# A change to a kernel

A Trainium2 kernel in raw Bass. Each change is traced through the code before it is run; then its result is given, and at the end why.

## The inputs

From the reference program:

~~~python
D_MODEL = 1024
BATCH = 1
SEQ = 256
DEPTH = 2
D_MIX = D_MODEL
HEAD_DIM = 64
RET_HEADS = 4
RET_WIDTH = RET_HEADS * HEAD_DIM
RET_CHUNK = 128
ROPE_BASE = 10000.0
NSA_HEADS = 8
NSA_KV_HEADS = 2
NSA_GROUP = NSA_HEADS // NSA_KV_HEADS
NSA_WIDTH = NSA_HEADS * HEAD_DIM
NSA_KV_WIDTH = NSA_KV_HEADS * HEAD_DIM
CMP_LEN = 32
CMP_STRIDE = 16
SEL_LEN = 64
N_SELECT = 16
WINDOW = 512
NSA_QBLOCK = 64
N_BRANCH = 3
FORCE_SCORE = 1.0e4
LRU_WIDTH = D_MIX - RET_WIDTH - NSA_WIDTH
LRU_BLOCKS = 4
LRU_BLOCK_DIM = LRU_WIDTH // LRU_BLOCKS
CONV_WIDTH = 4
LRU_C = 8.0
DEEPNORM_ALPHA = (2.0 * DEPTH) ** 0.25
DEEPNORM_BETA = (8.0 * DEPTH) ** -0.25
LN_EPS = 1e-5
IN_SIZES = (RET_WIDTH,) * 4 + (NSA_WIDTH,) + (NSA_KV_WIDTH,) * 6 + (NSA_WIDTH, NSA_HEADS * N_BRANCH, LRU_WIDTH, LRU_WIDTH)
D_IN = sum(IN_SIZES)
IN_SPLIT_POINTS = tuple(int(v) for v in np.cumsum(IN_SIZES)[:-1])
N_MIXERS = 2
DSW_GROUPS = ((128, 1), (512, 4), (2048, 16))
DSW_N_GROUPS = len(DSW_GROUPS)
def setup_inputs(seed=0):
    out = dict(first_inputs(seed))
    for name, value in second_inputs(seed + 1).items():
        if name != "x":
            out[name + "_2"] = value
    return out
def setup_inputs(seed=0):
    import zlib
    import numpy as np
    out = dict(_drawn_inputs(seed))
    spreads = {}
    factors = {'nsa_cmp_pos': 4.6,
     'lru_conv_b': 4.727,
     'lru_b_a': 8.0,
     'lru_b_x': 8.0,
     'norm_mix_2': 6.167,
     'norm_ffn_2': 3.516,
     'a_q_gain_2': 8.0,
     'a_k_gain_2': 8.0,
     'b_q_gain_2': 8.0,
     'b_k_gain_2': 8.0}
    for name, (base, spread) in spreads.items():
        noise = np.random.default_rng([zlib.crc32(name.encode()), seed]).standard_normal(out[name].shape)
        drawn = base * np.exp(spread * noise) if base else spread * noise
        out[name] = __import__('jax').numpy.asarray(drawn.astype(out[name].dtype))
    for name, factor in factors.items():
        out[name] = (out[name] * factor).astype(out[name].dtype)
    return out
~~~

## The kernel

This version passes the check below. Parts that the changes do not touch are left out, as marked.

~~~python
import math
from contextlib import ExitStack
import numpy as np
import concourse.bass as bass
from concourse import mybir
S = 256
TT = S // 128
D = 1024
KD = D // 128
HD = 64
LAYERS = 2
D_IN = 3352
# ... lines 13 to 25 left out
    half = HD // 2
# ... lines 27 to 70 left out
def build(nc, dram, out):
# ... lines 72 to 78 left out
    FIRST = {}
    def add_blocks(name, w, row0, rows, col_list, form, use):
        FIRST.setdefault(name, len(BLOCKS))
        for c0, n in col_list:
            BLOCKS.append(dict(w=w, row0=row0, kts=rows // 128, c0=c0, n=n, form=form, use=use,
                               first=True, last=True, act0=0, name=name))
# ... lines 85 to 93 left out
    def add_ffn(l):
        add_blocks(f"up{l}", dram["ffn_w1_2"][l], 0, D, [(512 * i, 512) for i in range(8)], "feat", "relu2")
        FIRST[f"down{l}"] = len(BLOCKS)
        for c in range(2):
            for k in range(4):
                BLOCKS.append(dict(w=dram["ffn_w2_2"][l], row0=k * D, kts=8, c0=512 * c, n=512, form="tok",
                                   use="residual", first=k == 0, last=k == 3, act0=8 * k, name=f"down{l}"))
    add_blocks("dsw", dram["a_w_qkv_2"][0], 0, D, [(512 * i, 512) for i in range(6)], "tok", "qk")
    add_blocks("dsw", dram["a_w_qkv_2"][0], 0, D, [(512 * i, 512) for i in range(6, 9)], "tok", "proj")
    add_blocks("dswo", dram["a_w_o_2"][0], 0, 512, [(0, 512), (512, 512)], "tok", "residual")
# ... lines 104 to 110 left out
    CHUNKS = [(b, j) for b in range(NB) for j in range(BLOCKS[b]["kts"] // 4)]
    CHUNK0 = [sum(x["kts"] // 4 for x in BLOCKS[:b]) for b in range(NB + 1)]
    RAW = 3
    RING = 4
# ... lines 115 to 122 left out
    PAIRED = [FIRST["out0"], FIRST["in1"], FIRST["out1"], FIRST["dsw"]]
# ... lines 124 to 129 left out
    def freed(b, half):
        before = sum(d["last"] for d in BLOCKS[:b])
        return before - bank(b, half) + half + 1 if paired(b) else before + 1
# ... lines 133 to 139 left out
    UNIT0 = [0, 16, 32, 40]
# ... lines 141 to 155 left out
    with ctx:
# ... lines 157 to 260 left out
        ps_mid = ctx.enter_context(nc.psum_tensor("ps_mid", [128, 2560], F))
        ps23, ps4, ps5, ps6 = ps_mid[:, 0:1024], ps_mid[:, 1024:1536], ps_mid[:, 1536:2048], ps_mid[:, 2048:2560]
        ps7 = ctx.enter_context(nc.psum_tensor("ps7", [128, 512], F))
        pair_bank = [ps6, ps7]
        nsa_bank = [ps4, ps5, ps23[:, 0:512], ps23[:, 512:1024], ps6, ps7]
        act_bank = [ps4, ps5, ps23[:, 0:512], ps23[:, 512:1024]]
# ... lines 267 to 273 left out
        acc_ready = sem("acc_ready")
        acc_free = [sem("acc_free0"), sem("acc_free1")]
# ... lines 276 to 324 left out
        ttr_done = sem("ttr_done")
# ... lines 326 to 367 left out
            return [qkv[:, :, c0 + step * j:c0 + step * j + 128] for j in range(2)], spread_columns(c0, step)
        def spread_columns(c0, step):
            v = qkv[:, 0:1, c0:c0 + 1]
            return bass.AP(v.tensor, v.offset, [v.ap[0], [step, 2], [4608, 2], [1, 128]])
        def nsa_weights(u):
            return nsa_P[:, u % 4, :] if u % 4 < 2 else y[:, u % 4 - 2, 256:640]
        def nsa_gate(i):
            return proj[:, i, COL["ng"]:COL["ng"] + 512]
        def dil_scores(e):
            return ps_mid[:, 1280 * e:1280 * e + 768], ps_mid[:, 1280 * e + 768:1280 * e + 1152]
        NEEDS = {"in0": X0, "out0": Y0, "in1": X1, "out1": Y1, "dsw": DSW_U, "dswo": DSW_Y,
                 "up0": FFN0_U, "moba": MOBA_U, "mobao": MOBA_Y, "up1": FFN1_U}
        def bank_of(a, i):
            return act_bank[i]
        def qk_block(b):
            if BLOCKS[b]["name"] == "dsw":
                i = b - FIRST["dsw"]
                return i, sq[i]
# ... lines 386 to 391 stand in the diff
        def stage_plan(ph, p):
            return [(ps5[:, S * c:S * c + S], [0], c) for c in range(2)]
        USED_BY = ["in0", "out0", "in1", "out1", "dsw", "dswo", "up0", "moba", "mobao", "up1"]
        last_block = {}
        for b, d in enumerate(BLOCKS):
            last_block[d["name"]] = b
        def blocks(name):
            return range(FIRST[name], last_block[name] + 1)
        def free_count(b):
            return sum(d["last"] for d in BLOCKS[:b])
        BIAS_BLOCK = 0
        HEAD_ACTS = {0: 0, 1: 1, 4: 2, 5: 3}
        Y_TILES = [0, 3, 1, 2]
        Y_ORDER = [0, 1, 6, 7, 2, 3, 4, 5]
        def tiles(b, half):
            return Y_ORDER if BLOCKS[b]["use"] == "deepnorm" and half == 0 else list(range(BLOCKS[b]["kts"]))
        def stage_count(ph, p, i):
            n = len(stage_plan(ph, p))
# ... lines 410 to 438 left out
        def _(sp):
# ... lines 440 to 458 left out
            for half in range(2):
                sp.wait_ge(acc_free[half], free_count(NB) - 1)
            sp.dma_start(rows[:, :, 0:512], x[:, :, 0:512]).then_inc(out_done, 16)
            for half in range(2):
                sp.wait_ge(acc_free[half], free_count(NB))
# ... lines 464 to 466 left out
        def _(pool):
# ... lines 468 to 470 left out
            def compression_operands(l):
# ... lines 472 to 482 left out
                if l == 0:
                    b = FIRST[f"in{l}"] + 1
                    for half in range(2):
                        pool.wait_ge(acc_free[half], free_count(b) + 1)
# ... lines 487 to 497 left out
            with nc.allow_non_contiguous_dma(reason="vectors of one element per partition"):
# ... lines 499 to 507 left out
                for half in range(2):
                    pool.wait_ge(acc_free[half], free_count(FIRST["in0"] + 3))
# ... lines 510 to 518 left out
                for u in range(DSW_HEADS + MOBA_HEADS):
                    g = UNIT0[2] + u
                    if u < 4:
                        for half in range(2):
                            pool.wait_ge(acc_free[half], freed(FIRST["dsw"] + 4, half))
                        pool.wait_ge(vec_out, 32)
                        pool.wait_ge(x_new, TT * LAYERS)
                    elif DSW_HEADS <= u < DSW_HEADS + 4:
                        for half in range(2):
                            pool.wait_ge(acc_free[half], free_count(FIRST["moba"]))
                    else:
                        pool.wait_ge(ttr_done, g - 4 + 1)
# ... lines 531 to 539 left out
        def _(pe):
            def operand(b, half, k):
                name = BLOCKS[b]["name"]
                if name.startswith("down") and half == 0:
                    pe.wait_ge(hl_done, HIDDEN0[int(name[-1])] + (BLOCKS[b]["act0"] + k) // 2 + 1)
                elif name in ("in1", "dsw") and b == FIRST[name]:
                    pe.wait_ge(at_lo, ACT0[NEEDS[name]] + 2 * half + k // 4 + 1)
                elif name in ("out0", "out1") and b == FIRST[name] and half == 0:
                    pe.wait_ge(at_lo, ACT0[NEEDS[name]] + Y_ORDER.index(k) // 2 + 1)
                elif b == FIRST[name] and half == 0:
                    a = NEEDS[name]
                    pe.wait_ge(at_lo, min(ACT0[a] + LRU_CHUNK[a] + k // 2 + 1, ACT0[a + 1]))
            def token_steps(b, half, ks):
                d = BLOCKS[b]
                n = d["n"]
                hidden = d["name"].startswith("down")
                o = sums(b, half)[:, 0:n]
                order = tiles(b, half)
                for k in ks:
                    c = CHUNK0[b] + k // 4
# ... lines 560 to 566 stand in the diff
                    elif half == 0 and k == [t for t in order if t // 4 == k // 4][0]:
                        pe.wait_ge(w_lo_done, split_count(c))
                    if b in (FIRST["dswo"], FIRST["mobao"]):
                        pe.wait_ge(pair_lo, 4 * (d["name"] == "mobao") + k + 1)
                    elif k % 2 == 0:
                        operand(b, half, k)
                    if hidden:
                        ah = h_hi[:, d["act0"] + k, 128 * half:128 * half + 128]
                        al = h_lo[:, d["act0"] + k, 128 * half:128 * half + 128]
                    elif d["name"] == "mobao" and k < 4:
                        hi, at_h, lo, at_l = block_operand(k)
                        ah = hi[:, at_h, 128 * half:128 * half + 128]
                        al = lo[:, at_l, 128 * half:128 * half + 128]
                    elif d["use"] == "deepnorm":
                        ah, al = mixed_operand(k, half)
                    else:
                        ah = act_hi[:, k, 128 * half:128 * half + 128]
                        al = act_lo[:, k, 128 * half:128 * half + 128]
                    wh, wl = w_hi[:, c % RING, k % 4, 0:n], w_lo[:, c % RING, k % 4, 0:n]
                    pe.matmul(o, ah, wh, start=first, stop=False)
# ... lines 587 to 590 left out
                    elif half == 1 and k % 4 == 3:
                        mm.then_inc(w_used, 1)
                    yield
            def tokens(b, half, ks):
                for _ in token_steps(b, half, ks):
                    pass
            def feature_steps(b, j):
# ... lines 598 to 600 left out
                for f in range(4):
                    if j == 0 and f % 2 == 0:
                        pe.wait_ge(acc_free[f // 2], freed(b, f // 2) - (2 if b == FIRST["up1"] else 1))
                    o = ps[f // 2][:, (f % 2) * S:(f % 2) * S + S]
                    cols = slice(128 * f, 128 * f + 128)
                    for k in range(4 * j, 4 * j + 4):
# ... lines 607 to 616 left out
                        if k == 4 * j + 3:
                            if j == 1 and f % 2 == 1:
                                mm.then_inc(acc_ready, 1)
                            elif j == 0 and f == 3:
# ... lines 621 to 633 left out
            def part(b, j, halfway=None):
                if BLOCKS[b]["form"] == "feat":
                    features(b, j, halfway)
                    return
                ks = range(4 * j, 4 * j + 4) if BLOCKS[b]["kts"] == 8 else range(2 * j, 2 * j + 2)
                tokens(b, 0, ks)
                if halfway:
                    halfway()
                tokens(b, 1, ks)
            def pair(b, midway, at, k, halves=(0, 1)):
                for half in halves:
                    for i in range(2):
                        tokens(b + i, half, range(k))
                        if (half, i) == at:
                            midway()
                        tokens(b + i, half, range(k, 8))
            def gemms(name, count=None, halfway=None, after={}):
                for i, b in enumerate(blocks(name)[:count]):
                    if b == 0:
                        first_block()
                        continue
                    if paired(b):
                        if i == 0:
                            pair(b, lambda: normalized_acts((name == "dsw") * 1, 1), (0, 1), 4)
                        continue
                    for j in range(2):
                        part(b, j, halfway=halfway if i == j == 0 else None)
                        if (i, j) in after:
                            after[i, j]()
            def first_block():
                transpose_acts(X0, x, KD, (0, 1))
                warm_up(3)
                for k in range(4):
                    if k == 2:
                        transpose_acts(X0, x, KD, (2, 3))
                    for half in range(2):
                        tokens(0, half, (k,))
                for half in range(2):
                    tokens(0, half, range(4, 8))
                bias_vectors()
            def bias_vectors():
                pe.wait_ge(hot_in, 16)
                pe.wait_ge(relb_in, 16)
                pe.wait_ge(relb_one, 1)
                for k in range(4):
                    cols = slice(8 * k, 8 * k + 8) if k < 3 else slice(0, 16)
                    o = (ps23[:, 0:512], ps23[:, 512:1024], ps6, ps7)[k]
                    mm = pe.matmul(o[0:8 if k < 3 else 16, 0:384], relb[:, cols], hot[0:33, k, :], start=True, stop=True)
                mm.then_inc(vec_ps, 1)
            def residual_acts(name, part):
                if name == "mobao" and part:
                    pe.wait_ge(acc_free[1], free_count(last_block[name]) + 1)
                for t in range(TT):
                    pe.wait_ge(acc_free[t], free_count(last_block[name]) + part)
                    for i in (2 * part, 2 * part + 1):
                        for k in (0, 1):
                            mm = pe.transpose(act_bank[i][:, 128 * (2 * k + t):128 * (2 * k + t) + 128],
                                              x[:, t, 128 * (2 * i + k):128 * (2 * i + k) + 128], ident[:, :])
                        if t == TT - 1:
                            mm.then_inc(at_ps, 1)
            def normalized_acts(l, t):
                pe.wait_ge(ln_norm, TT * l + t + 1)
                for k in range(KD):
                    mm = pe.transpose(act_bank[2 * t + k // 4][:, 128 * (k % 4):128 * (k % 4) + 128],
                                      x[:, t, 128 * k:128 * k + 128], ident[:, :])
                    if k % 4 == 3:
                        mm.then_inc(at_ps, 1)
            def transpose_acts(a, src, kts, chunks=None):
                for i in range(kts // 2) if chunks is None else chunks:
                    if a == X0 and i % 2 == 0:
                        pe.wait_ge(x_in[i // 2], 16)
# ... lines 705 to 715 left out
            def retention_transposes(l):
                pe.wait_ge(rot_done, l + 1)
                pe.wait_ge(lru_th, l + 1)
                for c in range(2):
                    for q in range(4):
                        p, t = q // 2, q % 2
                        mm = pe.transpose((ps7, ps5)[c][:, 128 * q:128 * q + 128],
                                          rot[:, t, 256 * c + 128 * p:256 * c + 128 * p + 128], ident[:, :])
                    mm.then_inc(stg_ps, 1)
            def retention_scores(l, heads):
                pe.wait_ge(stg_a, STG0[l] // 2 + 4)
                pe.wait_ge(stg_d, STG0[l] // 2 + 4)
                for h in heads:
# ... lines 729 to 731 left out
                    o = (ps7, ps5)[h % 2]
# ... lines 733 to 746 left out
            def nsa_pair_scores(l, p):
# ... lines 748 to 751 left out
                else:
                    pe.wait_ge(ttr_done, UNIT0[l] + 2 * p)
# ... lines 754 to 764 left out
            def nsa_weight_transposes(l, u):
                pe.wait_ge(p_scaled, UNIT0[l] + u + 1)
                if u:
                    nsa_emptied(l, u - 1)
                for i, at in enumerate((S, 0, 128)):
                    mm = pe.transpose(ps4[:, 128 * i:128 * i + 128], nsa_weights(u)[:, at:at + 128], ident[:, :])
# ... lines 771 to 816 left out
            def dil_pair_scores(p):
# ... lines 818 to 820 left out
                else:
                    pe.wait_ge(ttr_done, UNIT0[2] + 2 * p)
# ... lines 823 to 839 left out
            def dil_transposes(u, g):
                if g:
                    part_emptied(u, g - 1)
                else:
                    pe.wait_ge(p_scaled, UNIT0[2] + u + 1)
                    if u >= 2:
                        part_emptied(u - 2, 2)
                for i, at in enumerate((768 + 128 * g, S * g, S * g + 128)):
                    mm = pe.transpose(t_bank(2, u, g)[:, 128 * i:128 * i + 128], dil_P[:, u % 4, at:at + 128], ident[:, :])
                mm.then_inc(t_ready, 1)
            def dil_output(p, g):
                if g == 0 and p:
                    pe.wait_ge(pair_lo, p)
                o = ps7[:, S * (p % 2):S * (p % 2) + S]
                for e in range(2):
                    part_emptied(2 * p + e, g)
                pt = [dil_PT[:, (2 * g + e) % 6, :] for e in range(2)]
                v = lambda e, t: qkv[:, t, 512 * (6 + g) + 64 * (2 * p + e):512 * (6 + g) + 64 * (2 * p + e) + 64]
                for e in range(2):
                    pe.matmul(o[64 * e:64 * e + 64, :], v(e, 0), pt[e][:, 0:S], start=g == 0, stop=False)
                for e in range(2):
                    mm = pe.matmul(o[64 * e:64 * e + 64, 128:S], v(e, 1), pt[e][:, S:384], start=False, stop=g == 2)
# ... lines 862 to 868 stand in the diff
                            yield from chunk_steps(b, j)
                rest = dense()
                def ahead(count):
                    for _ in range(count):
                        next(rest)
                ahead(21)
                for i in range(2):
                    for n in range(6):
                        fold(i, n)
                        ahead(1)
                dil_pair_scores(0)
                ahead(8)
                dil_pair_scores(1)
# ... lines 882 to 903 stand in the diff
                    pe.wait_ge(ttr_done, UNIT0[3] + 2 * p)
                q = [stage[64 * e:64 * e + 64, p % 2, 0, :] for e in range(2)]
                k = [stage[64 * e:64 * e + 64, p % 2, 1, :] for e in range(2)]
                for e in range(2):
                    pe.matmul(ps23[:, 512 * e:512 * e + S], q[e][:, 128:256], k[e][:, :], start=True, stop=True)
                for e in range(2):
                    mm = pe.matmul(ps23[:, 512 * e + S:512 * e + 384], q[e][:, 0:128], k[e][:, 0:128], start=True, stop=True)
                mm.then_inc(s_ready, 2)
            def emptied(u):
                engine, n = emptied_by(3, u, 0)
                pe.wait_ge({"a": pt_a, "d": pt_d}[engine], n)
            def block_transposes(u):
                pe.wait_ge(p_scaled, UNIT0[3] + u + 1)
                if u:
                    emptied(u - 1)
                for i, at in enumerate((S, 0, 128)):
                    mm = pe.transpose(t_bank(3, u, 0)[:, 128 * i:128 * i + 128], block_P[:, u % 4, at:at + 128], ident[:, :])
                mm.then_inc(t_ready, 1)
            def block_output(p):
                pe.wait_ge(pair_lo, 4 + max(p - 1, 0))
                if p % 4 == 0:
                    for half in range(2):
                        pe.wait_ge(acc_free[half], freed(FIRST["moba"] + 2 + 3 * (p // 4), half))
# ... lines 927 to 935 left out
            def block_attention():
# ... lines 937 to 952 left out
                part(f + 2, 0)
                tokens(f + 2, 0, range(4, 8))
                tokens(f + 2, 1, range(4, 6))
                stage_pair(3, 0)
                tokens(f + 2, 1, range(6, 8))
# ... lines 958 to 978 left out
                for half in range(2):
                    tokens(o, half, (6,))
                tokens(o + 1, 0, (4, 5))
                for half in range(2):
                    tokens(o, half, (7,))
                tokens(o + 1, 0, (6, 7))
                tokens(o + 1, 1, (4,))
                residual_acts("mobao", 0)
                tokens(o + 1, 1, (5, 6, 7))
            def nsa_transposes(l, chunks, before):
                for half in range(2):
                    pe.wait_ge(acc_free[half], free_count(FIRST[f"in{l}"] + before))
# ... lines 991 to 1038 left out
            def lru_gates(l):
# ... lines 1040 to 1042 left out
                for i in range(2):
                    for c in range(2):
                        mm = pe.matmul((ps7, ps5)[i][:, S * c:S * c + S], gate_w[:, l, i, c, :], lru_w[:, 0, c, :], start=True, stop=True)
                mm.then_inc(lru_z, 1)
            def hybrid(l):
                gemms(f"in{l}", 2)
                f, o = FIRST[f"in{l}"], FIRST[f"out{l}"]
                part(f + 2, 0)
                nsa_transposes(l, (0, 1), 2)
                part(f + 2, 1)
# ... lines 1053 to 1082 left out
                        if u // 2 + 2 < 8:
                            nsa_pair_scores(l, u // 2 + 2)
                    if u in late:
                        late[u]()
                for _ in rest:
                    pass
                tokens(o, 0, (2, 3))
                tokens(o + 1, 0, (2, 3, 6, 7))
                for i in range(2):
                    tokens(o + i, 0, (4, 5))
                pair(o, lambda: normalized_acts(l, 0), (1, 1), 1, [1])
            def warm_up(count):
                for _ in range(count):
                    pe.matmul(ps7[:, 0:128], still, still, start=True, stop=True)
            still = st.rearrange("p a n -> p (a n)")
            pe.wait_ge(st_zero, 1)
            warm_up(8)
            pe.wait_ge(ident_in, 16)
            for l in range(LAYERS):
# ... lines 1102 to 1108 stand in the diff
            block_attention()
            gemms("up1", halfway=lambda: residual_acts("mobao", 1))
            gemms("down1")
        @block.scalar
        def _(act):
            def split_hi(c):
                b, j = CHUNKS[c]
                n = BLOCKS[b]["n"]
                act.wait_ge(w_arrived[c % RAW], arrived(c))
                if c >= RING:
                    was, part = CHUNKS[c - RING]
                    if part < BLOCKS[was]["kts"] // 4 - 1:
                        act.wait_ge(w_used, used(c - RING))
                    else:
                        act.wait_ge(acc_ready, ready(was, 1))
                act.activation(w_hi[:, c % RING, :, 0:n], w_raw[:, c % RAW, :, 0:n], ACT.Copy).then_inc(w_hi_done, 1)
            def hidden_hi(g):
                act.wait_ge(h_done, g + 1)
                k = (2 * (g % 16))
                act.activation(h_hi[:, k:k + 2, :].rearrange("p k n -> p (k n)"), y[:, 1, 512 * (g % 2):512 * (g % 2) + 512], ACT.Copy).then_inc(hh_done, 1)
            def take(b, half):
                d = BLOCKS[b]
                n = d["n"]
                if not d["last"] or d["use"] in ("deepnorm", "residual"):
                    return
                act.wait_ge(acc_ready, ready(b, half))
                at = bank(b, half)
                if d["name"] in ("dsw", "moba") and d["use"] == "proj":
                    act.wait_ge(rstd_done, 1 if d["name"] == "dsw" else 3)
                if d["use"] == "proj":
                    dst = proj if d["name"].startswith("in") else qkv
                    act.activation(dst[:, half, d["c0"]:d["c0"] + n], ps[at][:, 0:n], ACT.Copy,
                                   scale=1.0 if dst is proj else rstd[:, 0, half:half + 1]).then_inc(acc_free[at], 1)
                if d["use"] == "window":
                    act.activation(proj[:, half, d["c0"]:d["c0"] + 256], ps[at][:, 0:256], ACT.Copy)
                    act.activation(gate_c[:, half, :], ps[at][:, 256:280], ACT.Tanh, scale=0.5).then_inc(acc_free[at], 1)
                if d["use"] == "gate":
                    act.activation(nsa_gate(half), ps[at][:, :], ACT.Tanh, scale=0.5).then_inc(tanh_done, 1)
                if d["use"] == "qk":
                    i, squares = qk_block(b)
                    if i >= 8:
                        act.wait_ge(qk_norm, i - 1)
                    elif i == 2:
                        act.wait_ge(x_new, TT * LAYERS)
                    act.activation(qkv[:, half, d["c0"]:d["c0"] + n], ps[at][:, :], ACT.Copy)
                    act.activation(squares[:, half, :], ps[at][:, :], ACT.Square).then_inc(acc_free[at], 1)
                if d["use"] == "lru":
                    act.activation(lru_T[:, 2 * half:2 * half + 2, :].rearrange("p c n -> p (c n)"), ps[at][:, :], ACT.Copy).then_inc(acc_free[at], 1)
                if d["use"] == "relu2":
                    l = int(d["name"][-1])
                    g = HIDDEN0[l] + 2 * (b - FIRST[d["name"]]) + half
                    if g >= 2:
                        act.wait_ge(h_done, g - 1)
                    act.activation(y[:, 0, 512 * (g % 2):512 * (g % 2) + 512], ps[at][:, :], ACT.Relu).then_inc(acc_free[at], 1)
            def after_half(b, half, also=None):
# ... lines 1164 to 1166 left out
                elif half == 0:
# ... lines 1168 to 1181 left out
            def after_pair(b, begin=None):
                if b != FIRST["in1"] and b != FIRST["dsw"]:
# ... lines 1184 to 1196 left out
            def gemms(name, count=None, begin=None, also={}):
                for i, b in enumerate(blocks(name)[:count]):
                    if paired(b):
                        if i == 0:
                            after_pair(b, begin)
                        continue
                    for half in range(2):
                        after_half(b, half, also.get((i, half)))
                    if b == BIAS_BLOCK:
                        bias_vectors()
# ... lines 1207 to 1213 left out
            def acts_hi(a, kts, gain=None, chunks=None, free=True):
                if a and free:
                    act.wait_ge(acc_ready, 2 * last_block[USED_BY[a - 1]] + 2)
# ... lines 1217 to 1247 left out
            def units(ph, n, hooks={}, start=None, front={}):
# ... lines 1249 to 1259 left out
                def softmax(u):
                    gu = UNIT0[ph] + u
                    act.wait_ge(ttr_done, gu + 1)
# ... lines 1263 to 1274 left out
                if start == "first":
# ... lines 1276 to 1305 left out
            def dil_high(p):
                act.wait_ge(pair_ps, p + 1)
                act.activation(act_hi[:, p, :], ps7[:, S * (p % 2):S * (p % 2) + S], ACT.Copy).then_inc(pair_hi, 1)
            def dilated():
                f = FIRST["dsw"]
# ... lines 1311 to 1314 left out
                                       scale=qk_gain[:, 0:1]).then_inc(fold_a, 1)
                def softmax(u):
                    gu = UNIT0[2] + u
                    act.wait_ge(ttr_done, gu + 1)
                    p, m, dn = dil_P[:, u % 4, :], ttr[:, u % 4, :], den[:, gu % 16, :]
                    act.activation(p[:, 0:768], p[:, 0:768], ACT.Exp, bias=m[:, 1:2], scale=-1.0, accum_out=dn[:, 1:2])
                    act.activation(p[:, 768:1152], p[:, 768:1152], ACT.Exp, bias=m[:, 0:1], scale=-1.0,
                                   accum_out=dn[:, 0:1]).then_inc(p_ready, 1)
                def transposed(u, g):
                    act.wait_ge(t_ready, PCH0[2] + 6 * (u // 2) + 2 * g + u % 2 + 1)
                    act.activation(dil_PT[:, 2 * g + u % 2, :], t_bank(2, u, g)[:, 0:384], ACT.Copy).then_inc(pt_a, 1)
                after_half(f + 6, 0)
                after_half(f + 6, 1)
                folds(0)
                splits(f + 7, 0)
                folds(1)
                take(f + 7, 0)
                take(f + 7, 1)
                splits(f + 7, 1)
# ... lines 1334 to 1341 stand in the diff
                    transposed(a, 0)
                    if p:
                        dil_high(p - 1)
                    else:
                        softmax(3)
                    if p == 1:
                        softmax(4)
                    transposed(a, 1)
                    if p == 1:
                        softmax(5)
                    if p == 2:
                        softmax(6)
                    transposed(a, 2)
                    if p in (1, 2):
# ... lines 1356 to 1363 stand in the diff
                    act.wait_ge(acc_ready, 2 * last_block["moba"] + 2)
                hi, at, _, _ = block_operand(p)
                act.activation(hi[:, at, :], pair_bank[p % 2][:, 0:S], ACT.Copy).then_inc(pair_hi, 1)
            def block_attention():
                f = FIRST["moba"]
                after_half(f + 2, 0)
                units(3, MOBA_HEADS, start="stage")
                take(f + 2, 1)
                units(3, MOBA_HEADS, start="both")
                units(3, MOBA_HEADS, start="next")
                units(3, MOBA_HEADS, start="second pair")
                splits(f + 2, 1)
                take(f + 3, 0)
                def hook7():
                    take(f + 5, 0)
                    splits(f + 4, 1)
                units(3, MOBA_HEADS, {0: lambda: splits(f + 3, 0), 1: lambda: splits(f + 3, 1), 2: lambda: splits(f + 4, 0), 3: lambda: (take(f + 4, 0), take(f + 4, 1)), 5: lambda: splits(f + 4, 1), 6: lambda: splits(f + 5, 0), 8: lambda: take(f + 5, 0), 9: lambda: splits(f + 5, 1),
                                       14: lambda: splits(f + 6, 0)},
# ... lines 1382 to 1391 left out
            def hybrid(l):
                gemms(f"in{l}", 2)
# ... lines 1394 to 1404 left out
                def retention_gate():
                    for half in range(2):
                        act.wait_ge(acc_free[half], free_count(b + 4))
# ... lines 1408 to 1452 left out
            def mixed_hi(l, i):
# ... lines 1454 to 1456 left out
                else:
                    act.wait_ge(y_ready, 2 * l + i)
                    act.wait_ge(acc_ready, 2 * last_block[f"in{l}"] + 2)
# ... lines 1460 to 1462 left out
            def lru_gates(l):
                act.wait_ge(lru_z, l + 1)
                for i in range(2):
                    for c in range(2):
                        act.activation(lru_w[:, 1 + i, c, :], (ps7, ps5)[i][:, S * c:S * c + S], ACT.Tanh,
# ... lines 1468 to 1481 left out
            def square_sums(i):
                if i:
                    for half in range(2):
                        act.wait_ge(acc_free[half], free_count(FIRST[("", "up0", "moba", "up1")[i]]))
# ... lines 1486 to 1502 left out
            for l in range(LAYERS):
                hybrid(l)
                for t in range(TT):
                    splits(FIRST[f"out{l}"] + t, 0)
                    splits(FIRST[f"out{l}"] + t, 1)
                    if t:
                        take(FIRST[("in1", "dsw")[l]], 0)
                    normalized_scaled(l, t)
            gemms("dsw", 6, begin=lambda: square_sums(0))
            dilated()
            gemms("dswo", also={(1, 0): lambda: acts_hi(FFN0_U, KD, 2, (0, 1), False)})
            gemms("up0", also={(0, 0): lambda: residual_rest(FFN0_U, 2, 1)})
            gemms("down0", also={(7, 0): lambda: acts_hi(MOBA_U, KD, 1, (0, 1), False)})
            gemms("moba", 2, also={(0, 0): lambda: residual_rest(MOBA_U, 1, 2)})
# ... lines 1517 to 1522 left out
            gemms("up1", also={(0, 0): lambda: residual_rest(FFN1_U, 3, 3)})
            gemms("down1")
        @block.vector
        def _(dve):
# ... lines 1527 to 1566 left out
            def take(b, half):
                d = BLOCKS[b]
                n = d["n"]
                if not d["last"]:
                    return
                at = bank(b, half)
                if d["use"] in ("deepnorm", "residual"):
                    dve.wait_ge(acc_ready, ready(b, half))
                    r = x[:, half, d["c0"]:d["c0"] + n]
                    if d["use"] == "deepnorm":
                        dve.scalar_tensor_tensor(out=r, in0=r, scalar=ALPHA, in1=ps[at][:, 0:n],
                                                 op0=ALU.mult, op1=ALU.add).then_inc(acc_free[at], 1)
                    else:
                        w = rstd[:, 1, half:half + 1] if d["name"].startswith("down") else 1.0
                        dve.scalar_tensor_tensor(out=r, in0=sums(b, half)[:, 0:n], scalar=w, in1=r,
                                                 op0=ALU.mult, op1=ALU.add).then_inc(acc_free[at], 1)
                if d["use"] == "gate":
                    dve.wait_ge(tanh_done, 3 * int(d["name"][-1]) + half + 2)
                    dve.scalar_tensor_tensor(out=nsa_gate(half), in0=nsa_gate(half), scalar=1.0, in1=ps[at][:, :],
                                             op0=ALU.add, op1=ALU.mult).then_inc(acc_free[at], 1)
                if d["name"] == "moba" and d["use"] == "qk" and half == 1:
                    key = b - 1 in (FIRST["moba"], FIRST["moba"] + 3)
                    for t in range(TT):
                        dve.wait_ge(acc_free[bank(b, t)], freed(b, t))
                    done(dve.tensor_reduce(out=block_st[:, 5, 16 * key:16 * key + 16],
                                           in_=qk_block(b)[1].rearrange("p t (h d) -> p (t h) d", d=HD), axis=AX, op=ALU.add))
                    if key:
                        block_roots()
                        if b == FIRST["moba"] + 1:
                            block_norms(b)
                elif d["use"] == "qk" and half == 1:
                    for t in range(TT):
                        dve.wait_ge(acc_free[bank(b, t)], freed(b, t))
                    done(dve.tensor_reduce(out=st[:, 5, 0:16], in_=qk_block(b)[1].rearrange("p t (h d) -> p (t h) d", d=HD), axis=AX, op=ALU.add))
                    heads = [spread(rstd[:, i, 0:1], [(1, 2), (0, 8)]) for i in range(2)]
                    done(dve.tensor_tensor(st[:, 5, 0:16], st[:, 5, 0:16], heads[1], ALU.mult))
                    rsqrt(st[:, 5, 0:16], 1.0 / HD, 1e-6, st[:, 6, 0:16])
                    done(dve.tensor_tensor(st[:, 6, 0:16], st[:, 6, 0:16], heads[0], ALU.mult))
                    v = qkv[:, :, d["c0"]:d["c0"] + 512].rearrange("p t (h d) -> p t h d", d=HD)
                    dve.tensor_tensor(v, v, spread(st[:, 6, 0:1], [(8, 2), (1, 8), (0, HD)]), ALU.mult).then_inc(qk_norm, 1)
                if d["use"] == "relu2":
                    l = int(d["name"][-1])
                    g = HIDDEN0[l] + 2 * (b - FIRST[d["name"]]) + half
                    dve.wait_ge(acc_free[at], freed(b, half))
                    r = y[:, 0, 512 * (g % 2):512 * (g % 2) + 512]
                    dve.tensor_tensor(y[:, 1, 512 * (g % 2):512 * (g % 2) + 512], r, r, ALU.mult).then_inc(h_done, 1)
# ... lines 1613 to 1629 left out
            def after_half(b, half, also=None):
# ... lines 1631 to 1633 left out
                elif half == 0:
# ... lines 1635 to 1663 left out
            def gemms(name, count=None, begin=None, also={}):
                for i, b in enumerate(blocks(name)[:count]):
                    if paired(b):
                        if i == 0:
                            after_pair(b, begin)
                        continue
                    if name == "dsw":
                        splits(b, 0)
                        take(b - 1, 1)
                        splits(b, 1)
                        continue
                    for half in range(2):
                        after_half(b, half, also.get((i, half)))
# ... lines 1677 to 1716 left out
            def rotate():
                half = HD // 2
                def part(v, c0, e):
                    base = v[:, :, c0 + half * e:c0 + half * e + 1]
                    return spread(base, [(v.ap[1][0], 2), (HD, 8), (1, half)])
                for e in range(2):
                    cos, sin = [spread(rope[:, i, 0, 0:1], [(half, 2), (0, 8), (1, half)]) for i in range(2)]
                    dve.tensor_tensor(part(rot, 0, e), part(proj, COL["rq"], e), cos, ALU.mult)
                    done(dve.tensor_tensor(part(rot_b, 0, e), part(proj, COL["rq"], 1 - e), sin, ALU.mult))
                for e in range(2):
                    ins = dve.tensor_tensor(part(rot, 0, e), part(rot, 0, e), part(rot_b, 0, e), (ALU.subtract, ALU.add)[e])
                ins.then_inc(rot_done, 1)
            def units(ph, n, hooks={}, start=None):
# ... lines 1730 to 1741 left out
                def logits(u):
                    gu = UNIT0[ph] + u
# ... lines 1744 to 1755 left out
                    dve.tensor_tensor_reduce(out=weights(u)[:, S:384], in0=s0, in1=m0, scale=-1.0, scalar=3.0e38,
                                             op0=ALU.add, op1=ALU.min, accum_out=ttr[:, u % 4, 0:1]).then_inc(ttr_done, 1)
                def scaled(u):
                    gu = UNIT0[ph] + u
# ... lines 1760 to 1764 left out
                def gated_pair(u):
                    gu = UNIT0[ph] + u
# ... lines 1767 to 1781 left out
                if start == "first":
# ... lines 1783 to 1817 left out
            def gated_output(l, i):
                dve.wait_ge(acc_free[i], freed(FIRST[f"in{l}"] + 6, i))
# ... lines 1820 to 1827 left out
            def dilated():
                f = FIRST["dsw"]
# ... lines 1830 to 1833 left out
                def logits(u):
                    gu = UNIT0[2] + u
# ... lines 1836 to 1844 left out
                    ins.then_inc(ttr_done, 1)
                def scaled(u):
                    gu = UNIT0[2] + u
# ... lines 1848 to 1916 left out
            def decay_scores(l, h):
                dve.wait_ge(rs_ps, RET_HEADS * l + h + 1)
                o = (ps7, ps5)[h % 2]
# ... lines 1920 to 1928 left out
            def centred_values(l):
                for half in range(2):
                    dve.wait_ge(acc_free[half], free_count(FIRST[f"in{l}"] + 6))
# ... lines 1932 to 1992 left out
            def hybrid(l):
                gemms(f"in{l}", 2, begin=(lambda: scale_residual(0)) if l else None)
# ... lines 1995 to 1999 left out
                for half in range(2):
                    dve.wait_ge(acc_free[half], free_count(b + 1))
# ... lines 2002 to 2016 left out
                def hook6():
                    for half in range(2):
                        dve.wait_ge(acc_free[half], free_count(b + 3))
# ... lines 2020 to 2022 left out
                def hook8():
                    lru_gate(l)
                    dve.wait_ge(stg_ps, STG0[l] + 8)
                    dve.tensor_copy(ret_T[:, 2:4, :].rearrange("p c n -> p (c n)"), ps5[:, :]).then_inc(stg_d, 1)
# ... lines 2027 to 2064 left out
            def lru_conv(l, c):
                dve.wait_ge(acc_free[0], free_count(FIRST[f"in{l}"] + 3) + 1)
# ... lines 2067 to 2103 left out
            def deepnorm(l, t, c):
                b = FIRST[f"out{l}"] + c
                take(b, t)
                dve.wait_ge(acc_free[c], freed(b, t))
# ... lines 2108 to 2163 left out
            gemms("dsw", 6, begin=lambda: rms(0))
            dilated()
            gemms("dswo", also={(1, 0): lambda: acts_lo(FFN0_U, KD, 2, (0, 1))})
            gemms("up0", also={(0, 0): lambda: residual_rest(FFN0_U, 2, 1)})
            gemms("down0", also={(7, 0): lambda: acts_lo(MOBA_U, KD, 1, (0, 1))})
            gemms("moba", 2, also={(0, 0): lambda: residual_rest(MOBA_U, 1, 2)})
# ... lines 2170 to 2179 left out
            gemms("up1", also={(0, 0): lambda: residual_rest(FFN1_U, 3, 3)})
            gemms("down1")
# ... lines 2182 to 2194 left out
~~~

## The check

Each version is built for the chip and then run in the instruction-level simulator with its race detector on. The run must end, and the outputs must be finite and agree with the reference within bounds. A version can fail by a data race, a semaphore race, a deadlock, NaN or inf, wrong values, a read of memory that it has not written, or a refusal by the build. The simulator fills memory that was never written with NaN and refuses most reads of bytes that still belong to an earlier tile. The race detector takes semaphore waits and drains, with what follows from them, as order. Queue order serves between TensorE's matmuls and transposes, except in the row-tile case below; on another engine it does not order a compute instruction's write after an earlier compute instruction's read, whatever the distance. It also counts as data races, when nothing orders them, two engines on one PSUM bank and 32-partition quadrant, reads included; two matmuls from different row tiles of one tiling mode into one bank and quadrant; and two Pool instructions in which different Q7 cores both read or both write the same 16 partitions, the cores being counted from each operand's start partition. A wait on an engine's compute instruction covers its earlier compute instructions. Most reads of SBUF or PSUM bytes last written under another tensor's name are refused, padding included.

## Change 1, to the kernel above

~~~diff
--- before.py
+++ after.py
@@ -386,6 +386,8 @@
             i = (0, 1, None, 2, 3, None)[b - FIRST["moba"]]
             return 6 + i, sq[6 * (i % 2)]
         def sums(b, half):
+            if b == FIRST["dswo"]:
+                return (ps4, ps5)[half]
             return ps23[:, 512 * half:512 * half + 512] if b == FIRST["mobao"] + 1 else ps[bank(b, half)]
         def t_bank(ph, u, g):
             return ps[u % 2] if ph == 2 else ps4
@@ -560,7 +562,9 @@
                     first, last = d["first"] and k == order[0], d["last"] and k == order[-1]
                     if first and b == FIRST["mobao"] + 1:
                         pe.wait_ge(ttr_done, UNIT0[3] + MOBA_HEADS)
-                    elif first and freed(b, half) > 1:
+                    elif first and b == FIRST["dswo"]:
+                        pe.wait_ge(ttr_done, UNIT0[2] + 8)
+                    elif first and freed(b, half) > 1 and b != FIRST["dswo"] + 1:
                         pe.wait_ge(acc_free[bank(b, half)], freed(b, half) - 1)
                     if half == 0 and c < HEAD:
                         pe.wait_ge(w_lo_done, k + 1)
@@ -862,7 +866,7 @@
                 if g == 2:
                     mm.then_inc(pair_ps, 1)
             def dilated():
-                f = FIRST["dsw"]
+                f, o = FIRST["dsw"], FIRST["dswo"]
                 def dense():
                     for b in range(f + 6, f + 9):
                         for j in range(2):
@@ -882,22 +886,37 @@
                 for _ in rest:
                     pass
                 for p in range(4):
-                    for e in range(2):
-                        if p == 0:
-                            pe.wait_ge(acc_free[e], free_count(FIRST["dswo"]))
-                        dil_transposes(2 * p + e, 0)
                     a, b = 2 * p, 2 * p + 1
                     if p == 0:
+                        pe.wait_ge(acc_free[0], free_count(FIRST["dswo"]))
+                    dil_transposes(a, 0)
+                    if p == 3:
+                        tokens(o, 0, (1,))
+                    if p == 0:
                         dil_pair_scores(2)
+                        pe.wait_ge(acc_free[1], free_count(FIRST["dswo"]))
+                    dil_transposes(b, 0)
                     dil_transposes(a, 1)
+                    if p == 3:
+                        tokens(o, 1, (1,))
                     dil_transposes(b, 1)
                     dil_output(p, 0)
                     dil_transposes(a, 2)
                     dil_transposes(b, 2)
                     dil_output(p, 1)
+                    if p == 2:
+                        for half in range(2):
+                            tokens(o, half, (0,))
                     dil_output(p, 2)
                     if p == 1:
                         dil_pair_scores(3)
+                for half in range(2):
+                    tokens(o, half, (2,))
+                for half in range(2):
+                    tokens(o, half, (3,))
+                part(o + 1, 0)
+                residual_acts("dswo", 0)
+                part(o + 1, 1)
             def block_scores(p):
                 staged(3, p)
                 if p:
@@ -1102,7 +1121,6 @@
                 hybrid(l)
             gemms("dsw", 6)
             dilated()
-            gemms("dswo", after={(1, 0): lambda: residual_acts("dswo", 0)})
             gemms("up0", halfway=lambda: residual_acts("dswo", 1))
             gemms("down0", after={(7, 0): lambda: residual_acts("down0", 0)})
             gemms("moba", 2, halfway=lambda: residual_acts("down0", 1))
@@ -1334,8 +1352,8 @@
                 softmax(0)
                 softmax(1)
                 splits(f + 8, 0)
+                take(f + 8, 0)
                 softmax(2)
-                take(f + 8, 0)
                 take(f + 8, 1)
                 for p in range(4):
                     a, b = 2 * p, 2 * p + 1
@@ -1356,8 +1374,8 @@
                         transposed(b, 2)
                     if p == 2:
                         softmax(7)
+                dil_high(3)
                 splits(f + 8, 1)
-                dil_high(3)
             def pair_high(p):
                 act.wait_ge(pair_ps, 4 + p + 1)
                 if p == 4:
~~~

### Trace

1. The diff, hunk by hunk.
   - `sums`: block `dswo` (call it o) moves to `ps4` for half 0 and `ps5` for half 1.
   - `token_steps`: the first matmul of o waits `ttr_done`; the `acc_free` wait is dropped for o+1.
   - `dilated` on PE: binds `o`.
   - Its p loop: `dil_pair_scores(2)` moves before the `acc_free[1]` wait and unit 1's transposes, and o's matmuls are interleaved. o+1 and `residual_acts("dswo", 0)` follow.
   - Main PE list: `gemms("dswo", ...)` is removed.
   - Act: `take(f + 8, 0)` goes before `softmax(2)`, and `dil_high(3)` before `splits(f + 8, 1)`.

2. Does o in `ps4`/`ps5` meet live dilated scores? `dil_scores(0)` covers `ps_mid` columns 0 to 1151, which reaches `ps4` (1024 to 1535). `dil_scores(1)` covers 1280 to 2431: `ps4`, `ps5` and `ps6`. The last score matmuls are `dil_pair_scores(3)` at p = 1. o starts at p = 2 behind `pe.wait_ge(ttr_done, UNIT0[2] + 8)`, which is 40, the logits of all 8 units. That covers the reads of all scores. `dil_output` writes `ps7`, and `t_bank(2, u, g)` is `ps[u % 2]`. Nothing else printed in the loop writes `ps4` or `ps5` while o accumulates, so this closes.

3. Are the operands of o ready? `add_blocks("dswo", ..., 0, 512, ...)` gives kts = 4, one chunk and order 0, 1, 2, 3. At p = 2, k = 0 waits `pair_lo` >= 1, and `dil_output(2, 0)` has already waited for 2. At p = 3, k = 1 waits for 2. k = 2 and k = 3 wait for 3 and 4 after the loop. `first` holds at k = 0 and `last` at k = 3, so the accumulation has one start and one stop per half. This closes.

4. Can the weight chunk of o be split in time on Act? The lookahead shows in `block_attention`: `take(f + 3, 0)` comes before `splits(f + 3, 0)`, so `splits(b, 0)` must concern the following block's first chunk or a later one. Hence o's chunk is split by `splits(f + 8, 0)` or earlier, ahead of the p loop. The DVE counterpart is in left-out lines. `splits(f + 8, 1)` preceded `dil_high(3)` in the passing version, where o's fourth k depended on `dil_high(3)`. It therefore needs nothing from o's completion, and moving it back forms no cycle with that step.

5. Can the new order at p = 0 hang? PE waits `acc_free[0]`, transposes unit 0, then `dil_pair_scores(2)` waits `ttr_done` >= 36, the logits of unit 3. Those use scores issued earlier by `dil_pair_scores(1)`. Then comes `acc_free[1]`, served by `take(f + 8, 1)` after `softmax(2)`, which needs only the logits and mask of unit 2. Whether DVE puts a copy of unit 1's transposes before `logits(3)` is in left-out lines; no printed line shows a cycle. The `t_ready` order a0, b0, a1, b1, a2, b2 is unchanged.

6. Does o+1 lose protection by the dropped `acc_free` wait? It writes `ps[0]` and `ps[1]`, last used by `t_bank`. `dil_output(3, 2)` calls `part_emptied` for units 6 and 7, group 2, and the earlier groups were waited for likewise. o no longer occupies those banks, so o+1 needs no release from o there, and `take(f + 8, ...)` was waited for at p = 0. This closes. A consequence is that PE reaches the end of `part(o + 1, 0)` without any wait on DVE's reads of o's sums.

7. Now `residual_acts("dswo", 0)`. It runs after `part(o + 1, 0)`, which issues k = 0, 1 for both halves. The code is `for t in range(TT): pe.wait_ge(acc_free[t], free_count(last_block[name]) + part)` and then `for i in (2 * part, 2 * part + 1)`, transposing into `act_bank[i]`. With part = 0, i is 0 and 1, and `act_bank[0]`, `act_bank[1]` are `ps4` and `ps5`. These are now the very banks that hold o's sums.

8. First trip, t = 0. The wait is `acc_free[0]` >= free_count(o+1), the number of finished blocks through o. DVE's take of o half 0 raises it: `in0=sums(b, half)[:, 0:n]` reads `ps4`, then `.then_inc(acc_free[at], 1)` with at = bank(o, 0) = 0. So `ps4` is free. Next come i = 0, k = 0, 1 into `ps4` columns 0 to 127 and 256 to 383, then i = 1, k = 0, 1 into the same columns of `ps5`. `ps5` holds o's half 1 sums. DVE's take of half 1 reads all 512 columns and signals `acc_free[1]`.

9. Is the write to `ps5` at t = 0 ordered behind that read by anything? `acc_free[1]` is waited for only on the trip t = 1, after the t = 0 transposes have been issued. A wait on take(o, 0) covers earlier DVE work only, and take(o, 1) comes later. The waits inside `part(o + 1, 0)` are `pair_lo`, already satisfied, and the weight split; the printed lines show no wait on half 1's release. x does not help either: the t = 0 transposes read `x[:, 0, 0:512]`, updated by take(o, 0). The answer is no.

10. How soon does it bite? `acc_free[0]` is the event that lets PE proceed, and it fires when take(o, 0) ends. DVE's half 1 take of 512 columns can only follow that. PE needs just two short transposes into `ps4` before writing `ps5`. The Trainium skill's PSUM page says that a TensorE write and a VectorE read on one bank and quadrant must be kept apart by semaphores and that the hardware does not arbitrate. PE write and DVE read thus meet in `ps5` unordered, and part of o's half 1 sums may be overwritten before they are added. In the earlier version o's sums sat in `ps[0]`/`ps[1]`, so per-half waits sufficed for `ps4`/`ps5`.

11. Remaining places. `residual_acts("dswo", 1)` uses `act_bank[2]` and `act_bank[3]`, both in `ps23`, which o does not touch. The removed `gemms("dswo", ...)` leaves the same `part(o + 1, 0)`, residual, `part(o + 1, 1)` sequence, and `acc_ready` still rises for o half 0, o half 1, then o+1.

12. Weighing: hangs depend on unprinted DVE order and nothing printed supports one. The `ps5` write at t = 0 against take(o, 1) lacks an order on every schedule, and the detector counts it even where the values survive. The forecast is a data race on `ps5`.

Verdict before the run: it fails with a data race (chance of passing: 6 in 100).

### Result

The version failed with a data race.

~~~text
PsumBankConflict: PSUM bank conflict (core 0): PE WRITE(ps_mid) and the earlier DVE READ(ps_mid) both use PSUM bank 5, partitions 0-31, and nothing orders them: the earlier instruction is DVE instruction #702 and engine PE is only synchronized with DVE instructions through #701.
Prior Instruction I-8879 : DVE TensorScalarPtr wait:S[acc_ready]>=56 out=[dt.float32@x_res_set+1024:[[2048, 128], [1, 512]]] in=[dt.float32@ps_mid_set+1536:[[2560, 128], [1, 512]], 1, dt.float32@x_res_set+1024:[[2048, 128], [1, 512]]] op0=AluOpType.mult reverse0=False op1=AluOpType.add reverse1=False apply_transpose=False is_tensor_scalar_addr=False is_scalar_tensor_tensor=True is_tensor_tensor_scan=False negate_second_output=False  update:S[acc_free1]++1
Current Instruction I-3166 :  PE Matmult out=[dt.float32@ps_mid_set+1536:[[2560, 128], [1, 128]]] in=[dt.float32@ident_set:[[128, 128], [1, 128]], dt.float32@x_res_set+256:[[2048, 128], [1, 128]]] start_tensor_calc=True stop_tensor_calc=True is_transpose=True tile_size=(128, 128) tile_position=(0, 0) 
~~~

## Trying a fix

Step 9 found this fault. PE instruction I-3166 is the t = 0 transpose into `act_bank[1]`, bank 5. DVE instruction #702, I-8879, reads o's half 1 there and raises `acc_free1`, while PE is synchronized only through #701. Both banks' releases must precede the first trip.

~~~diff
--- before.py
+++ after.py
@@ -688,4 +688,6 @@
                 if name == "mobao" and part:
                     pe.wait_ge(acc_free[1], free_count(last_block[name]) + 1)
+                if name == "dswo" and not part:
+                    pe.wait_ge(acc_free[1], free_count(last_block[name]))
                 for t in range(TT):
                     pe.wait_ge(acc_free[t], free_count(last_block[name]) + part)
~~~

The added wait puts the release of o's half 1 before any transpose into `ps5`, and the t = 0 wait still covers `ps4`. It adds no new dependency to the program: the t = 1 trip already waits for the same semaphore and count before `part(o + 1, 1)`. The remaining risk is a second fault that the race hid, in left-out split or copy order or around o+1's banks. That risk looks small. Chance of passing: 89 in 100.

The patched version passed the check.

The run confirms that the added wait clears the race in the simulator; the patched version was not run on a chip. It cures the fault and keeps the whole change. The try said that the wait adds no new dependency and that both releases must precede the first trip. Neither is exact: the t = 0 transposes now wait for the half 1 take, as they did not in the failing version, and the two into `ps4` do so although only those into `ps5` need it. The printed lines show no other place to mend. The moved waits, takes and `dil_high(3)` were not tested one by one.

## Why change 1 failed

The deciding rule is the check's and that of the Trainium skill's PSUM page: two engines on one bank and quadrant need an order.

In the passing kernel the sums lay in `ps[bank(b, half)]`, and `elif first and freed(b, half) > 1` made the second block's half 1 wait `acc_free[1]` before the transposes. The change exempts that block with `b != FIRST["dswo"] + 1`.

By that page, where the two accesses meet at once, a chip raises `PSUM_COLLISION` and colliding reads return wrong data; PE could also overwrite sums not yet read.

The trace in hindsight. The forecast was right, by the right cause. Steps 7 to 9 decided it. One detail of step 9 is false: `part(o + 1, 0)` holds no `pair_lo` wait, since `if b in (FIRST["dswo"], FIRST["mobao"]):` leaves out the second `dswo` block and `operand` waits for nothing there. The conclusion of step 9 stands without it, as the weight split is the only wait printed for that part.

Step 6 noticed that PE reaches the end of `part(o + 1, 0)` without waiting on DVE's reads, which is the lost protection. Steps 4 and 5 rested on left-out lines (`splits`, the DVE copies). The patched version differs from the failing one only by the added wait and its run ended, so in the simulator the hang doubts of both steps close.

To carry over. When an accumulator moves into banks that a later writer fills, check that each of its writes is ordered behind the reads of the sums in that bank, by a wait of its own or by an earlier one, and what a dropped wait of the block in between was ordering.
